# A change to a kernel

A Trainium2 kernel in Tile. Each change is traced through the code before it is run; then its result is given, and at the end why.

## The inputs

From the reference program:

~~~python
D_MODEL = 2048
BATCH = 1
SEQ = 512
DEPTH = 2
DEC_BATCH = 1
DEC_SEQ = 64
PAST_LEN = 128
CHUNK = 64
N_EVEN = (DEPTH + 1) // 2
N_ODD = DEPTH // 2
A_HEADS = 8
A_HEAD_DIM = 128
A_WIDTH = A_HEADS * A_HEAD_DIM
IDX_HEADS = 16
IDX_DIM = 64
IDX_W_SCALE = (IDX_HEADS * IDX_DIM) ** -0.5
TOPK_MAX = 256
A_QBLOCK = 32
N_BUCKETS = 32
MAX_DISTANCE = 128
B_HEAD_DIM = 64
B_WIDTH = D_MODEL
B_HEADS = B_WIDTH // B_HEAD_DIM
B_GROUPS = 4
B_HPG = B_HEADS // B_GROUPS
B_STATE = 128
CONV_W = 4
B_CONV_DIM = B_WIDTH + 2 * B_GROUPS * B_STATE
DT_MIN = 1e-3
DT_MAX = 1e-1
C_HEADS = 16
Q_LORA = 512
KV_LORA = 512
QK_NOPE = 128
QK_ROPE = 64
V_DIM = 128
C_WIDTH = C_HEADS * V_DIM
ROPE_THETA = 10000.0
MLA_SCALE = (QK_NOPE + QK_ROPE) ** -0.5
C_QBLOCK = 128
ALPHA = (2 * DEPTH) ** 0.25
BETA = (8 * DEPTH) ** -0.25
EPS = 1e-5
SPLIT0 = (A_WIDTH, A_WIDTH, A_WIDTH, A_WIDTH, IDX_HEADS * IDX_DIM, IDX_DIM, IDX_HEADS, B_WIDTH, B_CONV_DIM, B_HEADS)
W_IN0 = sum(SPLIT0)
~~~

The reference program's inputs, by name, type and shape:

~~~text
x_prompt: float32 [1, 512, 2048]
x_sample: float32 [1, 64, 2048]
cache_a_k: float32 [1, 1, 128, 8, 128]
cache_a_v: float32 [1, 1, 128, 8, 128]
cache_a_kidx: float32 [1, 1, 128, 64]
state_b_conv: float32 [1, 1, 3, 3072]
state_b_ssm: float32 [1, 1, 32, 64, 128]
cache_c_latent: float32 [1, 1, 128, 512]
cache_c_krope: float32 [1, 1, 128, 64]
t5_bias: float32 [32, 8]
w_in0: float32 [1, 2048, 10352]
w_out0: float32 [1, 3072, 2048]
conv_w: float32 [1, 4, 3072]
conv_b: float32 [1, 3072]
dt_bias: float32 [1, 32]
a_log: float32 [1, 32]
d_skip: float32 [1, 32]
ssm_norm_w: float32 [1, 2048]
ln0_g: float32 [1, 2048]
ln0_b: float32 [1, 2048]
w_in1: float32 [1, 2048, 3136]
q_norm_w: float32 [1, 512]
kv_norm_w: float32 [1, 512]
w_uq: float32 [1, 512, 3072]
w_ukv: float32 [1, 512, 4096]
w_out1: float32 [1, 2048, 2048]
ln1_g: float32 [1, 2048]
ln1_b: float32 [1, 2048]
~~~

## The kernel

This version passes the check below. Parts that the changes do not touch are left out, as marked.

~~~python
import math
from contextlib import ExitStack
import numpy as np
import concourse.bass as bass
import concourse.tile as tile
from concourse import mybir
from concourse._compat import with_exitstack
import concourse._compat as _compat
def _warn_once_fixed(msg, *args, **kwargs):
    kwargs.pop("level", None)
    pass
_compat.warn_once_per_call_stack = _warn_once_fixed
_compat.log.warn_once_per_call_stack = _warn_once_fixed
try:
    import concourse.bass as _b
    _b.log.warn_once_per_call_stack = _warn_once_fixed
except Exception:
    pass
F32 = mybir.dt.float32
F32R = mybir.dt.float32r
I32 = mybir.dt.int32
AF = mybir.ActivationFunctionType
OP = mybir.AluOpType
AX = mybir.AxisListType
PSUM = bass.MemoryType.PSUM
DRAM = bass.MemoryType.DRAM
T = 576
TP = 512
TS = 64
HALF = 288
PAST = 128
NEG = -1e30
SENT = -3.0e38
INVIS = -2.5e38
ALPHA = (2 * 2) ** 0.25
EPS = 1e-5
A_SCALE = 128 ** -0.5
C_SCALE = 192 ** -0.5
IW_SCALE = (16 * 64) ** -0.5
G_ID, G_VIS, G_ONE = 0, 128, 256
G_LN = 384
G_QN = G_LN + 64
G_KVN = G_QN + 4
G_NORM = G_KVN + 4
G_D = G_NORM + 16
GC = G_D + 16
L_TRI, L_CEN, L_UP = 0, 128, 256
L_CW = 384
L_CB = L_CW + 96
L_ST = L_CB + 24
L_DTB = L_ST + 72
L_AL = L_DTB + 32
LC = L_AL + 32
def dram_ap(t, off, ap):
    return bass.AP(tensor=t.tensor, offset=t.offset + off, ap=ap)
@with_exitstack
def tile_step(ctx, tc, io, units, n_units):
    nc = tc.nc
    V, A, PL, PE, SP = nc.vector, nc.scalar, nc.gpsimd, nc.tensor, nc.sync
    gp = ctx.enter_context(tc.tile_pool(name="gp", bufs=1))
    wp = ctx.enter_context(tc.tile_pool(name="wp", bufs=4))
    xp = ctx.enter_context(tc.tile_pool(name="xp", bufs=1))
    sm = ctx.enter_context(tc.tile_pool(name="sm", bufs=4))
    pp = ctx.enter_context(tc.tile_pool(name="pp", bufs=2, space=PSUM))
    dp = ctx.enter_context(tc.tile_pool(name="dp", bufs=1, space=DRAM))
    mixs = dp.tile([24, 128, T], F32, name="mixs")
    ys = dp.tile([16, 128, T], F32, name="ys")
    gts = dp.tile([16, 128, T], F32, name="gts")
    gsc = dp.tile([8, 128, 640], F32, name="gsc")
    rows = dp.tile([2, 32, T], F32, name="rows")
    krs = dp.tile([64, T], F32, name="krs")
    qrs = dp.tile([8, 128, T], F32, name="qrs")
    wts = {}
    def w_load(u):
        if u >= n_units or ("raw", u) in wts:
            return
        off, n = units[u]
        raw = wp.tile([128, 1024], F32, name="wraw", tag="wraw", bufs=2)
        SP.dma_start(raw[:, :n], dram_ap(io["wall"], off, [[n, 128], [1, n]]))
        wts["raw", u] = raw
    def w_split(u):
        if u >= n_units or ("hi", u) in wts:
            return
        w_load(u)
        n = units[u][1]
        raw = wts["raw", u]
        hi = wp.tile([128, 1024], F32R, name="whi", tag="whi")
        lo = wp.tile([128, 1024], F32R, name="wlo", tag="wlo")
        A.copy(hi[:, :n], raw[:, :n])
        V.tensor_sub(lo[:, :n], raw[:, :n], hi[:, :n].bitcast(F32))
        wts["hi", u], wts["lo", u] = hi, lo
        wts["raw", u] = None
    def w_part(u, q, load):
        if ("raw", u) not in wts:
            wts["raw", u] = wp.tile([128, 1024], F32, name="wraw", tag="wraw", bufs=2)
            wts["hi", u] = wp.tile([128, 1024], F32R, name="whi", tag="whi")
            wts["lo", u] = wp.tile([128, 1024], F32R, name="wlo", tag="wlo")
        c = slice(256 * q, 256 * q + 256)
        raw, hi, lo = (wts[a, u] for a in ("raw", "hi", "lo"))
        if load:
            SP.dma_start(raw[:, c], dram_ap(io["wall"], units[u][0] + 256 * q, [[1024, 128], [1, 256]]))
        else:
            A.copy(hi[:, c], raw[:, c])
            V.tensor_sub(lo[:, c], raw[:, c], hi[:, c].bitcast(F32))
    def w_get(u):
        w_split(u)
        w_split(u + 1)
        return wts["hi", u], wts["lo", u]
    def w_ahead(u):
        w_split(u + 2)
        w_load(u + 3)
        w_load(u + 4)
    bg = []
    width = [2]
    def spawn(g):
        bg.append(g)
        return g
    def tick(n=1):
        for _ in range(n):
            for g in list(bg[:width[0]]):
                try:
                    next(g)
                except StopIteration:
                    bg.remove(g)
    def drain():
        while bg:
            tick()
    ucur = [0]
    def take():
        ucur[0] += 1
        return ucur[0] - 1
    def mm3(out, hi, lo, xh, xl, start, stop):
        for a, b, s in ((hi, xh, 0), (hi, xl, 1), (lo, xh, 2)):
            for hf in range(2):
                PE.matmul(out(hf), a, b(hf), start=start and s == 0, stop=stop and s == 2)
    def psd():
        return pp.tile([128, 2, 512], F32, name="pd", tag="d")
    def pss():
        return pp.tile([128, 512], F32, name="ps", tag="s")
    def pst():
        return pp.tile([128, 512], F32, name="pt", tag="t")
    def dense_block(mv, nk, post, m=128):
        ps = psd()
        for u8 in range(nk // 8):
            u = take()
            hi, lo = w_get(u)
            for q in range(2):
                for kk in range(4 * q, 4 * q + 4):
                    k = u8 * 8 + kk
                    xh, xl = mv(k)
                    mm3(lambda hf: ps[:m, hf, :HALF], hi[:, kk * 128:kk * 128 + m], lo[:, kk * 128:kk * 128 + m],
                        lambda hf: xh[:, hf * HALF:(hf + 1) * HALF], lambda hf: xl[:, hf * HALF:(hf + 1) * HALF],
                        k == 0, k == nk - 1)
                if q == 0:
                    w_ahead(u)
                else:
                    wts["hi", u] = wts["lo", u] = None
                if not (q == 1 and u8 == nk // 8 - 1):
                    tick()
        post(ps)
        tick()
    def dense_pair(mv, nk, posts, pre=None):
        pss_ = [psd(), psd()]
        for u8 in range(nk // 8):
            us = [take(), take()]
            ww = []
            for u in us:
                w_split(u)
                ww.append((wts["hi", u], wts["lo", u]))
            w_load(us[1] + 1)
            for kk in range(8):
                k = u8 * 8 + kk
                if pre is not None:
                    pre(k)
                xh, xl = mv(k)
                for ps, (hi, lo) in zip(pss_, ww):
                    mm3(lambda hf: ps[:, hf, :HALF], hi[:, kk * 128:kk * 128 + 128], lo[:, kk * 128:kk * 128 + 128],
                        lambda hf: xh[:, hf * HALF:(hf + 1) * HALF], lambda hf: xl[:, hf * HALF:(hf + 1) * HALF],
                        k == 0, k == nk - 1)
                if kk == 0:
                    w_split(us[1] + 1)
                    w_load(us[1] + 2)
                if kk % 2 == 1 and k < nk - 1:
                    tick()
            for u in us:
                wts["hi", u] = wts["lo", u] = None
        for ps, post in zip(pss_, posts):
            post(ps)
            tick()
    def dense_halves(mv, nk, nb, post, pre=None):
        us = [[0] * (nk // 8) for _ in range(nb)]
        for u8 in range(nk // 8):
            for b in range(nb):
                u = take()
                w_split(u)
                us[b][u8] = u
        pb = [psd() for _ in range(nb)]
        for hf in range(2):
            c = slice(hf * HALF, hf * HALF + HALF)
            for k in range(nk):
                if pre is not None:
                    pre(k, hf)
                x_h, x_l = mv(k)
                w = slice(128 * (k % 8), 128 * (k % 8) + 128)
                for b in range(nb):
                    hi, lo = wts["hi", us[b][k // 8]], wts["lo", us[b][k // 8]]
                    for i, (a, x) in enumerate(((hi, x_h), (hi, x_l), (lo, x_h))):
                        PE.matmul(pb[b][:, hf, :HALF], a[:, w], x[:, c], start=(k == 0 and i == 0),
                                  stop=(k == nk - 1 and i == 2))
                if k % 4 == 3:
                    tick()
            for b in range(nb):
                post(b, hf, pb[b][:, hf, :HALF])
        for b in range(nb):
            for u in us[b]:
                wts["hi", u] = wts["lo", u] = None
    def ev(ps):
        return ps[:, :, :HALF]
    def two(ap):
        return ap.rearrange("p (h n) -> p h n", h=2)
    cg = gp.tile([128, GC], F32, name="cg")
    ident = cg[:, G_ID:G_ID + 128]
    onecol = cg[:, G_ONE:G_ONE + 1]
    def stat_rows(srcs, count, ln, c0, n, outs):
        tiles = [(c, min(128, c0 + n - c)) for c in range(c0, c0 + n, 128)]
        w = len(tiles)
        p = pst()
        for j, s in enumerate(srcs):
            for i, (c, m) in enumerate(tiles):
                PE.matmul(p[:m, j * 8 + i:j * 8 + i + 1], s[:, c:c + m], onecol, start=True, stop=True)
        st = sm.tile([128, 6, 8], F32, name="st", tag="st", bufs=2)
        V.memset(st, 1.0)
        ns = len(srcs)
        last = tiles[-1][1]
        for q1, i0, i1 in ((128, 0, w - 1), (last, w - 1, w)):
            V.tensor_scalar(st[:q1, 0:ns, i0:i1], p[:q1, 0:16].rearrange("p (a b) -> p a b", b=8)[:, :ns, i0:i1],
                            1.0 / count, None, op0=OP.mult)
        x, r, t = st[:, 5, 0:w], st[:, 3, 0:w], st[:, 4, 0:w]
        mean, nm = st[:, 0, 0:w], st[:, 2, 0:w]
        if ln:
            V.tensor_mul(nm, mean, mean)
            V.scalar_tensor_tensor(x, st[:, 1, 0:w], EPS, nm, op0=OP.add, op1=OP.subtract)
            V.tensor_scalar(nm, mean, -1.0, None, op0=OP.mult)
        else:
            V.tensor_scalar(x, mean, EPS, None, op0=OP.add)
        V.tensor_scalar(t.bitcast(I32), x.bitcast(I32), 1, None, op0=OP.logical_shift_right)
        V.tensor_scalar(r.bitcast(I32), t.bitcast(I32), -1, 0x5f3759df, op0=OP.mult, op1=OP.add)
        for _ in range(3):
            V.scalar_tensor_tensor(t, r, -0.5, r, op0=OP.mult, op1=OP.mult)
            V.tensor_mul(t, t, x)
            V.scalar_tensor_tensor(r, t, 1.5, r, op0=OP.add, op1=OP.mult)
        yield
        for v, o in zip((r, nm), outs):
            p1 = pss()
            p2 = pst() if n > 512 else None
            for i, (c, m) in enumerate(tiles):
                d = p1[:, c - c0:c - c0 + m] if i < 4 else p2[:, :m]
                PE.matmul(d, v[:m, i:i + 1].to_broadcast([m, 128]), ident[:m, :m], start=True, stop=True)
            k = min(n, 512)
            A.copy(o[:, c0:c0 + k], p1[:, :k])
            if n > 512:
                V.tensor_copy(o[:, c0 + 512:c0 + n], p2[:, :n - 512])
        yield
    def softmax_parts(big, npt, qk, vn, vs, out, ready=lambda: True):
        S, PT = {}, {}
        for step in range(7):
# ... lines 267 to 269 left out
            if 0 <= j < 5:
                s = S.pop(j)
                p = pst()
                pt = big.tile([128, 512], F32, name="pt", tag="pt", bufs=npt)
# ... lines 274 to 297 left out
    def normalise(s, n, rows_, nm, scale=1.0, src=None):
        sums = sm.tile([128, 2], F32, name="sums", tag="sums")
        A.activation(s[:rows_, :n], (s if src is None else src)[:rows_, :n], AF.Exp, bias=nm[:rows_], scale=scale,
                     accum_out=sums[:rows_, 0:1])
        V.reciprocal(sums[:rows_, 1:2], sums[:rows_, 0:1])
        V.tensor_scalar(s[:rows_, :n], s[:rows_, :n], sums[:rows_, 1:2], None, op0=OP.mult)
    fpool = [tc.alloc_tile_pool(name="fp", bufs=20)]
    lp = tc.alloc_tile_pool(name="lp", bufs=1, side="right")
    def f():
        return fpool[0].tile([128, 584], F32, name="f", tag="f")
    xh = [xp.tile([128, T], F32R, name=f"xh{k}") for k in range(16)]
    xl = [xp.tile([128, T], F32R, name=f"xl{k}") for k in range(16)]
    cl = lp.tile([128, LC], F32, name="cl")
    xraw = {}
    def x_load(k):
        if k < 16:
            xraw[k] = f()
            SP.dma_start(xraw[k][:, :T], io["xT"][k])
    def x_split(k):
        r = xraw.pop(k)
        A.copy(xh[k], r[:, :T])
        V.tensor_sub(xl[k], r[:, :T], xh[k].bitcast(F32))
# ... lines 320 to 327 left out
    fo = io["o"]
    W = {}
# ... lines 330 to 334 left out
    dtn = lp.tile([128, 5, 32], F32, name="dtn")
    ncn = lp.tile([128, 5, 32], F32, name="ncn")
    etl = lp.tile([128, 5, 32], F32, name="etl")
    ela = lp.tile([128, 5, 32], F32, name="ela")
    def post_b0(ps):
# ... lines 340 to 348 left out
        for src, n in ((ikp, 512), (iks, 192)):
            h = lp.tile([128, 512], F32R, name="ikh", tag="xdt", bufs=5)
            l = lp.tile([128, 512], F32R, name="ikl", tag="xdt", bufs=5)
# ... lines 352 to 356 left out
    def small_proj(b):
# ... lines 358 to 376 left out
        A.activation(z, z, AF.Exp, scale=-1.0)
        V.tensor_scalar(w, z, 2.0, None, op0=OP.add)
# ... lines 379 to 384 left out
        V.scalar_tensor_tensor(q, q, 1.0, z, op0=OP.add, op1=OP.mult)
        V.tensor_scalar(w, dtx, 0.0, None, op0=OP.max)
        V.scalar_tensor_tensor(dtn, q, 2.0, w, op0=OP.mult, op1=OP.add)
# ... lines 388 to 394 left out
        for a, (m, dst) in enumerate(((cen, ncn), (up, etl), (one, ela))):
            PE.matmul(p[:, a * 160:a * 160 + 128], m, adt[:, 0:4, :], start=True, stop=True)
            mm = 128 if a == 2 else 64
            PE.matmul(p[:mm, a * 160 + 128:a * 160 + 160], m[:64, :mm], adt[:64, 4, :], start=True, stop=True)
        for a, dst in enumerate((ncn, etl, ela)):
            for rr, c0, c1 in ((128, 0, 4), (128 if a == 2 else 64, 4, 5)):
                A.activation(dst[:rr, c0:c1],
                             p[:rr, a * 160:(a + 1) * 160].rearrange("p (i c) -> p i c", c=32)[:, c0:c1],
                             AF.Copy if a == 0 else AF.Exp, scale=-1.0 if a == 0 else 1.0)
        yield
        for a, m in enumerate((cen, tri)):
            p, p2 = pss(), pst()
            for i in range(4):
                PE.matmul(p[:32, i * 128:(i + 1) * 128], adt[:, i, :], m, start=True, stop=True)
            PE.matmul(p2[:32, 0:64], adt[:64, 4, :], m[:64, :64], start=True, stop=True)
            r = f()
            fn = AF.Copy if a == 0 else AF.Exp
# ... lines 412 to 415 left out
    def idx_pair(j, iq):
        for par in range(2):
            h = 2 * j + par
            pr = slice(64 * par, 64 * par + 64)
            for i in (1, 2, 3):
                n = 128 * (i + 1)
                p = pss()
                qs = slice(i * 128, (i + 1) * 128)
                PE.matmul(p[:, :n], iq[par][:, qs], ikh[0][:, 0:n], start=True, stop=False)
                PE.matmul(p[:, :n], iq[par][pr, qs], ikl[0][pr, 0:n], start=False, stop=True)
                parts = [(p[:, :n], W[i][:, :n], iwn[:, i, h:h + 1])]
                if i == 1:
                    PE.matmul(p[:64, 256:448], iq[par][:, 512:576], ikh[1][:, 0:192], start=True, stop=False)
                    PE.matmul(p[:64, 256:448], iq[par][pr, 512:576], ikl[1][pr, 0:192], start=False, stop=True)
                    parts.append((p[:64, 256:448], W[1][:64, 256:448], iwn[:64, 4, h:h + 1]))
                r = f()
                for src, dst, w in parts:
# ... lines 433 to 438 left out
                yield
        idx_done.append(j)
    idx_done = []
    def topk():
# ... lines 443 to 447 left out
        for s, n in jobs:
            pr = s.shape[0]
            for r in range(n):
                m8 = sm.tile([128, 8], F32, name="m8", tag="m8", bufs=2)
# ... lines 452 to 456 left out
            yield
        topk_done.append(1)
    topk_done = []
    def t5_prep():
# ... lines 461 to 465 left out
        for h in range(8):
            p, p2 = pss(), pst()
            col = e2[:32, 128 + h:129 + h].to_broadcast([32, 128])
            PE.matmul(p, col, e1[:32, 0:512], start=True, stop=True)
            PE.matmul(p2[:, 0:128], col, e2[:32, 0:128], start=True, stop=True)
            r, r2 = f(), f()
            V.tensor_copy(r[:, 0:512], p)
# ... lines 473 to 475 left out
            yield
    mvx = lambda k: (xh[k], xl[k])
    iqs = {}
    def post_iq(j):
        def post(ps):
# ... lines 481 to 483 left out
            X_ = []
            for par in range(2):
                x = lp.tile([128, T], F32R, name="iqx", tag="RG"[par], bufs=2)
                a, b = (slice(0, 64), slice(64, 128))[::1 if par == 0 else -1]
                pv = ps[a, :, :HALF]
                A.copy(two(x[a]), pv)
                V.tensor_sub(two(x[b]), pv, two(x[a].bitcast(F32)))
                X_.append(x)
            spawn(idx_pair(j, X_))
            if j == 7:
                spawn(topk())
        return post
    def pre_x(k):
        if k < 8 and k % 2 == 0:
            for u in range(2):
                w_part(u, k // 2, False)
        x_split(k)
        x_load(k + 8)
    dense_pair(mvx, 16, [post_b0, post_iq(0)], pre=pre_x)
    spawn(t5_prep())
    width[0] = 2
    for j in range(1, 8):
        dense_block(mvx, 16, post_iq(j))
        tick()
    bco = lp.tile([128, 24, 2, 3], F32, name="bco")
    X = {}
    def post_conv(cb, key):
        def post(ps):
            raw = f()
            PL.memset(raw[:, 0:3], 0.0)
            PL.tensor_scalar(raw[:, 515:518], cl[:, L_ST + 3 * cb:L_ST + 3 * cb + 3], 1.0, None, op0=OP.mult)
            A.copy(raw[:, 3:291], ps[:, 0, 0:288])
            A.copy(raw[:, 291:515], ps[:, 1, 0:224])
            A.copy(raw[:, 518:582], ps[:, 1, 224:288])
            PL.tensor_scalar(bco[:, cb, 0, :], raw[:, 512:515], 1.0, None, op0=OP.mult)
            PL.tensor_scalar(bco[:, cb, 1, :], raw[:, 579:582], 1.0, None, op0=OP.mult)
            acc = f()
            a = acc[:, :579]
# ... lines 522 to 530 left out
    cw2 = lp.tile([128, 120], F32, name="cw2")
    V.tensor_scalar(cw2, cl[:, L_CW:L_CW + 120], 0.5, None, op0=OP.mult)
    cw, cbias = cw2[:, 0:96], cw2[:, 96:120]
    def silu_from(ps, dst=None):
        zh, th = f(), f()
        A.activation(two(zh[:, :T]), ev(ps), AF.Copy, scale=0.5)
        A.activation(th[:, :T], zh[:, :T], AF.Tanh)
        V.scalar_tensor_tensor(zh[:, :T], th[:, :T], 1.0, zh[:, :T], op0=OP.add, op1=OP.mult)
        return zh
    def post_z(key):
        def post(ps):
            X[key] = silu_from(ps)
        return post
    def hslot():
        return lp.tile([128, 512], F32, name="hst", tag="hst", bufs=5)
    def ssd(g):
        B_, C_ = X.pop(("B", g)), X.pop(("C", g))
        col = lambda i: slice(128 * i, 128 * i + 128) if i < 4 else slice(515, 579)
        hs0 = hslot()
        SP.dma_start(hs0, io["ssm"][:, 512 * g:512 * g + 512])
        cbm = lp.tile([128, 576], F32, name="cbm", tag="cbm", bufs=1)
        tri = cl[:, L_TRI:L_TRI + 128]
        p, p2 = pss(), pst()
        for i in range(4):
            PE.matmul(p[:, i * 128:(i + 1) * 128], B_[:, col(i)], C_[:, col(i)], start=True, stop=True)
        PE.matmul(p2[:64, 0:64], B_[:, col(4)], C_[:, col(4)], start=True, stop=True)
        V.tensor_mul(cbm[:, 0:512].rearrange("p (i n) -> p i n", n=128), p.rearrange("p (i n) -> p i n", n=128),
                     tri[:, None, :].to_broadcast([128, 4, 128]))
        V.tensor_mul(cbm[:64, 512:576], p2[:64, 0:64], tri[:64, :64])
        yield
        bn = lp.tile([128, 640], F32, name="bn", tag="bn", bufs=1)
# ... lines 562 to 567 left out
        yield
        hsl = slice(8 * g, 8 * g + 8)
        v8 = lambda ap: ap.rearrange("p (h d) -> p h d", d=64)
        xdt = []
        for i in range(5):
# ... lines 573 to 576 left out
            xd = lp.tile([128, 512], F32, name="xdt", tag="xdt", bufs=5)
            V.tensor_mul(v8(xd[:m]), v8(p[:m]), dtn[:m, i, hsl].unsqueeze(2).to_broadcast([m, 8, 64]))
            xdt.append(xd)
            yield
        hst = {4: hs0}
        for i in (4, 0, 1, 2, 3):
            m = 128 if i < 4 else 64
            x2 = lp.tile([128, 512], F32, name="tmp", tag="tmp", bufs=2)
            PL.tensor_mul(v8(x2[:m]), v8(xdt[i][:m]), etl[:m, i, hsl].unsqueeze(2).to_broadcast([m, 8, 64]))
            yield
            p = pss()
            PE.matmul(p, bn[:m, i * 128:(i + 1) * 128], x2[:m], start=True, stop=True)
            hn = hslot()
            if i == 0:
                A.copy(hn, p)
            else:
                h0 = hst[4] if i == 4 else hst[i]
                PL.tensor_mul(v8(hn), v8(h0), ela[:, i, hsl].unsqueeze(2).to_broadcast([128, 8, 64]))
                V.tensor_add(hn, hn, p)
            if i in (3, 4):
                SP.dma_start(fo["ssm"][0 if i == 3 else 1, :, 512 * g:512 * g + 512], hn)
            else:
                hst[i + 1] = hn
# ... lines 600 to 602 left out
        for j in range(4):
            G_ = []
            ea = lp.tile([128, T], F32, name="ea", tag="ea", bufs=1)
# ... lines 606 to 608 left out
            for par in range(2):
                h = 8 * g + 2 * j + par
                R = lp.tile([128, T], F32, name="R", tag="R", bufs=2)
                SP.dma_start(R, dram_ap(rows[0], h * T, [[0, 128], [1, T]]))
                G = lp.tile([128, T], F32, name="G", tag="G", bufs=2)
                for i in range(5):
                    m = 128 if i < 4 else 64
                    cs = slice(128 * i, 128 * i + m)
                    V.tensor_scalar(G[:m, cs], R[:m, cs], ncn[:m, i, h:h + 1], 0.0, op0=OP.add, op1=OP.min)
                A.activation(G[:, 0:512], G[:, 0:512], AF.Exp)
                A.activation(G[:64, 512:576], G[:64, 512:576], AF.Exp)
                V.tensor_mul(G[:, 0:512], G[:, 0:512], cbm[:, 0:512])
                V.tensor_mul(G[:64, 512:576], G[:64, 512:576], cbm[:64, 512:576])
                G_.append(G)
            xt = X.pop(("x", g, j))
            xd = lp.tile([128, T], F32, name="tmp", tag="tmp", bufs=2)
            dcol = cg[:, G_D + 4 * g + j:G_D + 4 * g + j + 1]
            PL.tensor_scalar(xd[:, 0:512], xt[:, 0:512], dcol, None, op0=OP.mult)
            PL.tensor_scalar(xd[:, 512:576], xt[:, 515:579], dcol, None, op0=OP.mult)
            yield
            pa, pi = pss(), pst()
            for i in range(4):
                for par in range(2):
                    PE.matmul(pa[64 * par:64 * par + 64, 128 * i:128 * i + 128],
                              xdt[i][:, 128 * j + 64 * par:128 * j + 64 * par + 64],
                              G_[par][:, 128 * i:128 * i + 128], start=True, stop=True)
            for par in range(2):
                PE.matmul(pi[64 * par:64 * par + 64, 448:512],
                          xdt[4][:64, 128 * j + 64 * par:128 * j + 64 * par + 64],
                          G_[par][:64, 512:576], start=True, stop=True)
            for i in range(1, 5):
                m = 128 if i < 4 else 64
                PE.matmul(pi[:, 128 * (i - 1):128 * (i - 1) + m], hst[i][:, 128 * j:128 * j + 128], C_[:, col(i)],
                          start=True, stop=True)
            y = f()
            V.tensor_add(y[:, 0:512], pa, xd[:, 0:512])
            V.tensor_add(y[:, 512:576], pi[:, 448:512], xd[:, 512:576])
            t1 = lp.tile([128, 448], F32, name="tmp", tag="tmp", bufs=2)
            V.tensor_mul(t1, pi[:, 0:448], ea[:, 128:576])
            PL.tensor_add(y[:, 128:576], y[:, 128:576], t1)
            while ("z", g, j) not in X:
                yield
            zt = X.pop(("z", g, j))
            PL.tensor_mul(y[:, :T], y[:, :T], zt[:, :T])
            if sqs is None:
                sqs = f()
                A.activation(sqs[:, :T], y[:, :T], AF.Square)
            else:
                sq = f()
                A.activation(sq[:, :T], y[:, :T], AF.Square)
                PL.tensor_add(sqs[:, :T], sqs[:, :T], sq[:, :T])
            ys_[j] = y
            yield
        rb = f()
        rg = stat_rows([sqs], 512, False, 0, T, [rb])
        next(rg)
        yield
        next(rg)
        for j in range(4):
            y = ys_[j]
            nw = cg[:, G_NORM + 4 * g + j:G_NORM + 4 * g + j + 1]
            V.scalar_tensor_tensor(y[:, :T], y[:, :T], nw, rb[:, :T], op0=OP.mult, op1=OP.mult)
            SP.dma_start(mixs[4 * g + j], y[:, :T])
        yield
    width[0] = 2
    for g in range(4):
        dense_block(mvx, 16, post_conv(16 + g, ("B", g)))
        dense_block(mvx, 16, post_conv(20 + g, ("C", g)))
        for j in range(4):
            dense_block(mvx, 16, post_conv(4 * g + j, ("x", g, j)))
        if g == 3:
            SP.dma_start(fo["bconv"], bco)
        spawn(ssd(g))
        for j in range(4):
            dense_block(mvx, 16, post_z(("z", g, j)))
    ATT = {}
    def post_a(kind, h):
        def post(ps):
            if kind == "g":
                ATT["g", h] = silu_from(ps)
                return
            t = f()
            A.copy(two(t[:, :T]), ev(ps))
            ATT[kind, h] = t
            if kind == "k":
                SP.dma_start(fo["ak"][h], t[:, :T])
            if kind == "v":
                SP.dma_start(fo["av"][h], t[:, :T])
        return post
    def attn_a(h, ap_):
        assert topk_done
        q, k, v = (ATT.pop((c, h)) for c in "qkv")
        ck = ap_.tile([128, 128], F32, name="ck", tag="ck", bufs=2)
        cv = ap_.tile([128, 128], F32, name="cv", tag="cv", bufs=2)
# ... lines 703 to 706 left out
        BM = [f(), f(), f()]
        PL.tensor_add(BM[2][:, 0:512], Th[:, 0:512], W[3][:, 0:512])
        PL.tensor_add(BM[1][:, 0:384], Th[:, 128:512], W[2][:, 0:384])
        PL.tensor_add(BM[0][:, 0:256], Th[:, 256:512], W[1][:, 0:256])
        PL.tensor_add(BM[0][:64, 256:448], Th[:64, 256:448], W[1][:64, 256:448])
        PL.tensor_add(BM[1][:, 384:512], Th[:, 384:512], cg[:, G_VIS:G_VIS + 128])
        bias = {0: BM[1][:, 384:512], 1: BM[0][:, 0:256], 2: BM[1][:, 0:384], 3: BM[2][:, 0:512], 4: BM[0][:64, 256:448]}
        p, p2 = pss(), pst()
        for i in range(4):
# ... lines 716 to 719 left out
        vs = ap_.tile([64, 128], F32, name="vs", tag="vs", bufs=2)
        A.copy(vs, p2[:64, 0:128])
        yield
        def qk(i):
            p = pss()
            if i < 4:
                n, r = 128 * (i + 1), 128
                PE.matmul(p[:, :n], q[:, i * 128:(i + 1) * 128], k[:, 0:n], start=True, stop=True)
            else:
                n, r = 192, 64
                PE.matmul(p[:64, 0:128], q[:, 512:576], ck, start=True, stop=True)
                PE.matmul(p[:64, 128:192], q[:, 512:576], k[:, 512:576], start=True, stop=True)
            s = f()
            V.scalar_tensor_tensor(s[:r, :n], p[:r, :n], A_SCALE, bias[i], op0=OP.mult, op1=OP.add)
            nm = sm.tile([128, 1], F32, name="nm", tag="nm")
            V.tensor_reduce(nm[:r], s[:r, :n], axis=AX.X, op=OP.max, negate=True)
            normalise(s, n, r, nm)
            return s
        def out(j, o):
            g = ATT["g", h]
            c = slice(128 * j, 128 * j + 128) if j < 4 else slice(512, 576)
            V.tensor_mul(g[:, c], o, g[:, c])
            if j == 4:
                ATT.pop(("g", h))
                SP.dma_start(mixs[16 + h], g[:, :T])
        for _ in softmax_parts(ap_, 4, qk, lambda kt: vn[:, kt * 128:(kt + 1) * 128],
# ... lines 746 to 752 left out
    for kind, h in order:
        dense_block(mvx, 16, post_a(kind, h))
        if kind == "v":
            if ap_ is None:
                drain()
                lp.release()
                ap_ = tc.alloc_tile_pool(name="apool", bufs=1, side="right", reuse_waits="tile")
            spawn(attn_a(h, ap_))
    ar = []
    arp = []
    mraw = {}
    def m_load(k):
        if k < 24 and k not in mraw:
            mraw[k] = f()
            SP.dma_start(mraw[k][:, :T], mixs[k])
    def pre_m(k):
        if k == 16:
            drain()
            for i in W:
                W[i] = None
            ap_.release()
            arp.append(tc.alloc_tile_pool(name="arp", bufs=1, side="right", reuse_waits="tile"))
            ar.extend(arp[0].tile([128, T if a < 8 else 704], F32R, name=f"ar{a}") for a in range(16))
        m_load(k)
        if k != 15:
            m_load(k + 1)
        r = mraw.pop(k)
        h, l = mvm(k)
        A.copy(h[:, :T], r[:, :T])
        V.tensor_sub(l[:, :T], r[:, :T], h[:, :T].bitcast(F32))
    def mvm(k):
        return (xh[k], xl[k]) if k < 16 else (ar[k - 16][:, :T], ar[k - 8][:, :T])
    Y, XR = {}, {}
    S12 = []
    def res_load(o, src):
        if o < 16 and o not in XR:
            XR[o] = f()
            SP.dma_start(XR[o][:, :T], src[o])
            if src is ys:
                c = G_LN + 16 + o
                A.activation(XR[o][:, :T], XR[o][:, :T], AF.Identity, bias=cg[:, c:c + 1])
    def post_out(o, src):
        def post(ps, c=slice(0, T), eng=PL):
            if o not in Y:
                res_load(o, src)
                Y[o] = f()
            x, y = XR[o], Y[o]
            n = c.stop - c.start
            v = two if n == T else (lambda ap: ap)
            V.scalar_tensor_tensor(v(y[:, c]), v(x[:, c]), ALPHA, ev(ps) if n == T else ps, op0=OP.mult, op1=OP.add)
            if not S12:
                S12.extend([f(), f()])
                A.copy(S12[0][:, :T], y[:, :T])
                A.activation(S12[1][:, :T], y[:, :T], AF.Square)
            else:
                A.activation(x[:, c], y[:, c], AF.Square)
                eng.tensor_add(S12[0][:, c], S12[0][:, c], y[:, c])
                eng.tensor_add(S12[1][:, c], S12[1][:, c], x[:, c])
            if c.stop == T:
                XR[o] = None
            if 1 < o + 1 < 16:
                res_load(o + 1, src)
        return post
    def ln_stats(hf):
        if not LNR:
            LNR.extend([f(), f()])
        g = stat_rows(S12, 2048, True, hf * HALF, HALF, LNR)
        next(g)
        next(g)
    def ln_tile(o, hf, lc, eng):
        y = Y[o][:, hf * HALF:hf * HALF + HALF]
        rb, nm = (r[:, hf * HALF:hf * HALF + HALF] for r in LNR)
        eng.tensor_add(y, y, nm)
        c = G_LN + 32 * lc + o
        V.scalar_tensor_tensor(y, y, cg[:, c:c + 1], rb, op0=OP.mult, op1=OP.mult)
        return y, cg[:, c + 16:c + 17]
    def out_last(o0):
        posts = {}
        def post(b, hf, ps):
            o = o0 + b
            if o not in posts:
                posts[o] = post_out(o, o_src[0])
            posts[o](ps, slice(hf * HALF, hf * HALF + HALF), V)
            if o == 15:
                ln_stats(hf)
        return post
    LNR = []
    o_src = [io["xT"]]
    dense_pair(mvm, 24, [post_out(0, io["xT"]), post_out(1, io["xT"])], pre=pre_m)
    for o in range(2, 15):
        dense_block(mvm, 24, post_out(o, io["xT"]))
    dense_halves(mvm, 24, 1, out_last(15))
    S12.clear()
    ready = [0]
    def ln0_tile(o, hf):
        t, b = ln_tile(o, hf, 0, V if o % 4 == 3 else PL)
        c = slice(hf * HALF, hf * HALF + HALF)
        A.activation(xh[o][:, c], t, AF.Identity, bias=b)
        V.scalar_tensor_tensor(xl[o][:, c], t, b, xh[o][:, c].bitcast(F32), op0=OP.add, op1=OP.subtract)
        if hf == 1:
            SP.dma_start(ys[o], Y[o][:, :T])
    def pre_y(k, hf):
        while ready[0] < 16 * hf + min(16, k + 3):
            ln0_tile(ready[0] % 16, ready[0] // 16)
            ready[0] += 1
    CQ = {}
    def post_c(kind, j):
        def post(ps):
            t = f()
            A.copy(two(t[:, :T]), ev(ps))
            CQ[kind, j] = t
            if j == 3:
                spawn(c_norm(kind))
        return post
    def c_norm(kind):
        ts_ = [CQ.pop((kind, j)) for j in range(4)]
        s = f()
        A.activation(s[:, :T], ts_[0][:, :T], AF.Square)
        for j in range(1, 4):
            q = f()
            A.activation(q[:, :T], ts_[j][:, :T], AF.Square)
            PL.tensor_add(s[:, :T], s[:, :T], q[:, :T])
        yield
        yield
        rb = f()
        rg = stat_rows([s], 512, False, 0, T, [rb])
        next(rg)
        yield
        next(rg)
        yield
        for j in range(4):
            t = ts_[j]
            c = (G_QN if kind == "q" else G_KVN) + j
            V.scalar_tensor_tensor(t[:, :T], t[:, :T], cg[:, c:c + 1], rb[:, :T], op0=OP.mult, op1=OP.mult)
            if kind == "q":
                h, l = ar[j], ar[4 + j]
                A.copy(h[:, :T], t[:, :T])
                V.tensor_sub(l[:, :T], t[:, :T], h[:, :T].bitcast(F32))
            else:
                SP.dma_start(fo["lat"][j], t[:, :T])
                h, l = ar[8 + j], ar[12 + j]
                p = f()
                SP.dma_start(p[:, 0:128], io["latp"][j])
                for d0, d1, src in ((0, 512, t[:, 0:512]), (640, 704, t[:, 512:576]), (512, 640, p[:, 0:128])):
                    A.copy(h[:, d0:d1], src)
                    V.tensor_sub(l[:, d0:d1], src, h[:, d0:d1].bitcast(F32))
            yield
    def swap_halves(dst, src, n):
        for b in range(0, n, 64):
            SP.dma_start(dst[b:b + 32, :T], src[b + 32:b + 64, :T])
            SP.dma_start(dst[b + 32:b + 64, :T], src[b:b + 32, :T])
    ropet = []
    def rope(t, sw, n):
        if not ropet:
            for a in range(2):
                ropet.append(f())
                SP.dma_start(ropet[a][:, :T], io["rope"][:, a])
        PL.tensor_mul(sw[:n, :T], sw[:n, :T], ropet[1][:n, :T])
        V.tensor_mul(t[:n, :T], t[:n, :T], ropet[0][:n, :T])
        V.tensor_add(t[:n, :T], t[:n, :T], sw[:n, :T])
    def post_kr(ps):
        t, sw = f(), f()
        A.copy(two(t[:64, :T]), ev(ps)[:64])
        swap_halves(sw, t, 64)
        rope(t, sw, 64)
        SP.dma_start(fo["krope"], t[:64, :T])
        SP.dma_start(krs, t[:64, :T])
    def post_gate(j):
        def post(ps):
            g = silu_from(ps)
            SP.dma_start(gts[j], g[:, :T])
        return post
    cq01 = [f(), f()]
    def post_c01(b, hf, ps):
        A.copy(cq01[b][:, hf * HALF:hf * HALF + HALF], ps)
        CQ["q", b] = cq01[b]
    dense_halves(mvx, 16, 2, post_c01, pre=pre_y)
    Y.clear()
    LNR.clear()
    for j in (2, 3):
        dense_block(mvx, 16, post_c("q", j))
    for j in range(4):
        dense_block(mvx, 16, post_c("kv", j))
    dense_block(mvx, 16, post_kr, m=64)
    for j in range(16):
        dense_block(mvx, 16, post_gate(j))
    cqh, cql, lah, lal = ar[0:4], ar[4:8], ar[8:12], ar[12:16]
    def half_unit(ps, hi, lo, base, mh, ml, n):
        for k in range(4):
            w = slice(base + 128 * k, base + 128 * k + 128)
            mm3(lambda hf: ps[:, hf, :n], hi[:, w], lo[:, w],
                lambda hf: mh[k][:, hf * n:(hf + 1) * n], lambda hf: ml[k][:, hf * n:(hf + 1) * n], k == 0, k == 3)
            if k == 1:
                tick()
    for p_ in range(8):
        if p_ % 2 == 0:
            u = take()
            hi, lo = w_get(u)
        ps = psd()
        half_unit(ps, hi, lo, 512 * (p_ % 2), cqh, cql, HALF)
        if p_ % 2 == 0:
            w_ahead(u)
        t, sw = f(), f()
        A.copy(two(t[:, :T]), ev(ps))
        swap_halves(sw, t, 128)
        rope(t, sw, 128)
        SP.dma_start(qrs[p_], t[:, :T])
        tick()
    drain()
    ropet.clear()
    fpool[0].release()
    cp = tc.alloc_tile_pool(name="cp", bufs=2, reuse_waits="tile")
    tok = [(128 * i, 128) for i in range(5)] + [(640, 64)]
    done = {}
    krh = cp.tile([128, 704], F32R, name="krh", bufs=1)
    krl = cp.tile([128, 704], F32R, name="krl", bufs=1)
    for d0, n, src in ((0, 512, krs[:, 0:512]), (512, 128, io["krp"]), (640, 64, krs[:, 512:576])):
        r = cp.tile([128, 512], F32, name="s", tag="s", bufs=2)
        SP.dma_start(r[0:64, :n], src)
        SP.dma_start(r[64:128, :n], src)
        A.copy(krh[:, d0:d0 + n], r[:, :n])
        V.tensor_sub(krl[:, d0:d0 + n], r[:, :n], krh[:, d0:d0 + n].bitcast(F32))
    def attn_c(h, knh, knl, qr, vn):
        par = h % 2
        pr = slice(64 * par, 64 * par + 64)
        vc = slice(128 * par, 128 * par + 128)
        g = cp.tile([128, T], F32, name="gate", tag="gate", bufs=1)
        SP.dma_start(g, gts[h])
        def qk(i):
            p = pss()
            if i < 4:
                n, r, q0, k0 = 128 * (i + 1), 128, 128 * i, 0
            else:
                n, r, q0, k0 = 192, 64, 512, 512
            qs, ks = slice(q0, q0 + r), slice(k0, k0 + n)
            PE.matmul(p[:r, :n], xh[h][:, qs], knh[:, ks], start=True, stop=False)
            PE.matmul(p[:r, :n], xh[h][:, qs], knl[:, ks], start=False, stop=False)
            PE.matmul(p[:r, :n], xl[h][:, qs], knh[:, ks], start=False, stop=False)
            PE.matmul(p[:r, :n], qr[:, qs], krh[:, ks], start=False, stop=False)
            PE.matmul(p[:r, :n], qr[pr, qs], krl[pr, ks], start=False, stop=True)
            if i < 4:
                V.memset(p[0:64, 128 * i + 64:128 * i + 128], NEG)
            nm = sm.tile([128, 2], F32, name="nmc", tag="nmc")
            V.tensor_reduce(nm[:r, 0:1], p[:r, :n], axis=AX.X, op=OP.max)
            V.tensor_scalar(nm[:r, 1:2], nm[:r, 0:1], -C_SCALE, None, op0=OP.mult)
            s = cp.tile([128, 512], F32, name="s", tag="s", bufs=2)
            normalise(s, n, r, nm[:, 1:2], scale=C_SCALE, src=p)
            return s
        def out(j, o):
            c = slice(128 * j, 128 * j + 128) if j < 4 else slice(512, 576)
            V.tensor_mul(g[:, c], o, g[:, c])
            if j == 4:
                A.copy(xh[h], g)
                V.tensor_sub(xl[h], g, xh[h].bitcast(F32))
                done[h] = 1
        for _ in softmax_parts(cp, 2, qk, lambda kt: vn[:, kt, vc],
                               lambda a: vn[:, 4, vc] if a == 0 else vn[:64, 5, vc], out):
            yield
    def need(h):
        while h >= 0 and h not in done:
            tick()
    width[0] = 1
    for pr_ in range(8):
        u = take()
        hi, lo = w_get(u)
        for par in range(2):
            h = 2 * pr_ + par
            ps = psd()
            half_unit(ps, hi, lo, 512 * par, cqh, cql, HALF)
            A.copy(two(xh[h]), ev(ps))
            V.tensor_sub(two(xl[h]), ev(ps), two(xh[h].bitcast(F32)))
            if par == 0:
                w_ahead(u)
            tick()
        t = cp.tile([128, T], F32, name="t", tag="t", bufs=1)
        SP.dma_start(t, qrs[pr_])
        qrx = []
        for par in range(2):
            x = cp.tile([128, T], F32R, name="qrx", tag="qrx", bufs=4)
            a, b = (slice(0, 64), slice(64, 128))[::1 if par == 0 else -1]
            A.copy(x[a], t[a])
            V.tensor_sub(x[b], t[a], x[a].bitcast(F32))
            qrx.append(x)
        u = take()
        hi, lo = w_get(u)
        kns = []
        for par in range(2):
            ps = psd()
            half_unit(ps, hi, lo, 512 * par, lah, lal, 352)
            need(2 * pr_ + par - 2)
            kh = cp.tile([128, 704], F32R, name="knh", tag="knh", bufs=2)
            kl = cp.tile([128, 704], F32R, name="knl", tag="knl", bufs=2)
            A.copy(two(kh), ps[:, :, :352])
            V.tensor_sub(two(kl), ps[:, :, :352], two(kh.bitcast(F32)))
            kns.append((kh, kl))
            if par == 0:
                w_ahead(u)
            tick()
        u = take()
        hi, lo = w_get(u)
        need(2 * pr_ - 3)
        vn = cp.tile([128, 6, 256], F32, name="vn", tag="vn", bufs=2)
        for tt in range(3):
            ps = psd()
            for hf in range(2):
                c0, m = tok[2 * tt + hf]
                for k in range(4):
                    w = slice(256 * k, 256 * k + 256)
                    for s, (a, b) in enumerate(((lah, hi), (lal, hi), (lah, lo))):
                        PE.matmul(ps[:m, hf, :256], a[k][:, c0:c0 + m], b[:, w], start=(k == 0 and s == 0),
                                  stop=(k == 3 and s == 2))
                if tt == 1 and hf == 0:
                    w_ahead(u)
                if hf == 0:
                    tick()
            if tt < 2:
                A.copy(vn[:, 2 * tt:2 * tt + 2], ps[:, :, :256])
            else:
                A.copy(vn[:, 4], ps[:, 0, :256])
                A.copy(vn[:64, 5], ps[:64, 1, :256])
            tick()
        for par in range(2):
            spawn(attn_c(2 * pr_ + par, *kns[par], qrx[par], vn))
    def pre_o(k):
        need(k)
        if k == 15:
            drain()
            cp.release()
            fpool[0] = tc.alloc_tile_pool(name="fq", bufs=20, reuse_waits="tile")
    XR.clear()
    o_src[0] = ys
    dense_pair(mvx, 16, [post_out(0, ys), post_out(1, ys)], pre=pre_o)
    for o in range(2, 14):
        dense_block(mvx, 16, post_out(o, ys))
    dense_halves(mvx, 16, 2, out_last(14))
    for hf in range(2):
        for o in range(16):
            t, b = ln_tile(o, hf, 1, PL if o % 3 == 2 else V)
            A.activation(t, t, AF.Identity, bias=b)
            SP.dma_start(fo["y"][o, :, hf * HALF:hf * HALF + HALF], t)
    fpool[0].release()
    arp[0].release()
_A = 1024
_COLS0 = {"q": 0, "k": _A, "v": 2 * _A, "g": 3 * _A, "iq": 4 * _A, "ik": 5 * _A, "iw": 5 * _A + 64,
          "z": 5 * _A + 80, "x": 5 * _A + 80 + 2048, "dt": 5 * _A + 80 + 2048 + 3072}
def _blk(w, cols):
    b = w[:, cols]
    if b.shape[1] < 128:
        b = np.concatenate([b, np.zeros((b.shape[0], 128 - b.shape[1]), b.dtype)], axis=1)
    return b.reshape(-1, 128, 128)
def _units_of(b):
    return [b[8 * i:8 * i + 8].transpose(1, 0, 2).reshape(128, 1024) for i in range(b.shape[0] // 8)]
def _pack_weights(w_in0, w_out0, w_in1, w_uq, w_ukv, w_out1):
    c = _COLS0
    r = lambda a, n=128: list(range(a, a + n))
    units = []
    def pair(b1, b2):
        for a, b in zip(_units_of(b1), _units_of(b2)):
            units.extend((a, b))
    b0 = _blk(w_in0, r(c["ik"], 64) + r(c["dt"], 32) + r(c["iw"], 16))
    pair(b0, _blk(w_in0, r(c["iq"])))
    for j in range(1, 8):
        units.extend(_units_of(_blk(w_in0, r(c["iq"] + 128 * j))))
    for g in range(4):
        xs = [c["x"] + 2048 + 128 * g, c["x"] + 2560 + 128 * g]
        xs += [c["x"] + 512 * g + 128 * j for j in range(4)] + [c["z"] + 512 * g + 128 * j for j in range(4)]
        for o in xs:
            units.extend(_units_of(_blk(w_in0, r(o))))
    order = []
    for h in range(7):
        order += [("q", h), ("k", h), ("v", h), ("g", h)]
    order = order[:-1] + [("q", 7), ("k", 7), ("v", 7), ("g", 6), ("g", 7)]
    for kind, h in order:
        units.extend(_units_of(_blk(w_in0, r(c[kind] + 128 * h))))
    wo = np.concatenate([w_out0[1024:], w_out0[:1024]], axis=0)
    pair(_blk(wo, r(0)), _blk(wo, r(128)))
    for o in range(2, 16):
        units.extend(_units_of(_blk(wo, r(128 * o))))
    pair(_blk(w_in1, r(0)), _blk(w_in1, r(128)))
    for o in range(2, 8):
        units.extend(_units_of(_blk(w_in1, r(128 * o))))
    units.extend(_units_of(_blk(w_in1, r(1024, 64))))
    for o in range(16):
        units.extend(_units_of(_blk(w_in1, r(1088 + 128 * o))))
    half = lambda w, cols: w[:, cols].reshape(4, 128, -1).transpose(1, 0, 2).reshape(128, -1)
    qr = [half(w_uq, sum((r(192 * h + 128, 64) for h in (2 * p, 2 * p + 1)), [])) for p in range(8)]
    for p in range(0, 8, 2):
        units.append(np.concatenate(qr[p:p + 2], axis=1))
    for p in range(8):
        hs = (2 * p, 2 * p + 1)
        units.append(np.concatenate([half(w_uq, r(192 * h)) for h in hs], axis=1))
        units.append(np.concatenate([half(w_ukv, r(256 * h)) for h in hs], axis=1))
        units.append(half(w_ukv, sum((r(256 * h + 128) for h in hs), [])))
    pair(_blk(w_out1, r(0)), _blk(w_out1, r(128)))
    for o in range(2, 14):
        units.extend(_units_of(_blk(w_out1, r(128 * o))))
    pair(_blk(w_out1, r(128 * 14)), _blk(w_out1, r(128 * 15)))
    table, off = [], 0
    for u in units:
        table.append((off, u.shape[1]))
        off += u.size
    return np.concatenate([u.reshape(-1) for u in units]), table
def _bucket(rel):
    n = abs(rel)
    b = n if n < 8 else 7 + sum(n >= t for t in (8, 12, 16, 23, 32, 46, 64, 91))
    return b + (16 if rel < 0 else 0)
def _layout(i):
# ... lines 1160 to 1170 left out
    vis = np.where((idx[:, None] < 64) & (idx[None, :] >= 64), f32(NEG), f32(0)).astype(f32)
    a["cg"] = np.concatenate([ident, vis, np.ones((128, 128), f32), col(i["ln0_g"][0]), col(i["ln0_b"][0]),
                              col(i["ln1_g"][0]), col(i["ln1_b"][0]), col(i["q_norm_w"][0]), col(i["kv_norm_w"][0]),
                              col(i["ssm_norm_w"][0]), col(np.repeat(i["d_skip"][0], 64))], axis=1)
# ... lines 1175 to 1197 left out
_OUTS = {"y": (16, 128, T), "ak": (8, 128, T), "av": (8, 128, T), "kidx": (64, T), "bconv": (128, 24, 2, 3),
         "ssm": (2, 128, 2048), "lat": (4, 128, T), "krope": (64, T)}
def _unlayout(r):
    c = np.ascontiguousarray
    def both(a, shape):
        a = a.reshape(-1, T).T
        return c(a[:TP]).reshape((TP,) + shape), c(a[TP:]).reshape((TS,) + shape)
    yp, ys = both(r["y"], (2048,))
    kp, ks = both(r["ak"], (8, 128))
    vp, vs = both(r["av"], (8, 128))
# ... lines 1208 to 1212 left out
    n = lambda a: a[None, None]
    return (yp[None], ys[None], n(kp), n(ks), n(vp), n(vs), n(ip), n(is_), n(bc[0]), n(bc[1]), n(sm[0]), n(sm[1]),
            n(lp), n(ls), n(rp), n(rs))
def kernel(**inputs):
# ... lines 1217 to 1222 left out
    io = {k: nc.dram_tensor(f"in_{k}", v.shape, _mybir.dt.from_np(v.dtype), kind="ExternalInput").ap()
          for k, v in arrays.items()}
    io["o"] = {k: nc.dram_tensor(f"out_{k}", s, F32, kind="ExternalOutput").ap() for k, s in _OUTS.items()}
    with _tile.TileContext(nc, schedule_with_timeline_sim=True) as tc:
        tile_step(tc, io, table, len(table))
    r = _run(nc, [{f"in_{k}": v for k, v in arrays.items()}], core_ids=[0])
    return _unlayout({k: np.asarray(r.results[0][f"out_{k}"]) for k in _OUTS})
~~~

## The check

Each version is built for the chip and then run in the instruction-level simulator with its race detector on. The run must end, and the outputs must be finite and agree with the reference within bounds. A version can fail by a data race, a semaphore race, a deadlock, NaN or inf, wrong values, a read of memory that it has not written, or a refusal by the build. The simulator fills memory that was never written with NaN and refuses most reads of bytes that still belong to an earlier tile. Tile gives a tile its slot at its first write; tiles of one tag take their slots in the order in which the code first writes them, while other ready work may be reordered; a deadlock over slots is found when the kernel is built.

## Change 1, to the kernel above

~~~diff
--- before.py
+++ after.py
@@ -815,7 +815,8 @@
         return post
     def ln_stats(hf):
         if not LNR:
-            LNR.extend([f(), f()])
+            arp.append(tc.alloc_tile_pool(name="lnp", bufs=1, side="right", reuse_waits="tile"))
+            LNR.extend(arp[1].tile([128, T], F32, name=f"lnr{j}") for j in range(2))
         g = stat_rows(S12, 2048, True, hf * HALF, HALF, LNR)
         next(g)
         next(g)
@@ -929,6 +930,7 @@
     dense_halves(mvx, 16, 2, post_c01, pre=pre_y)
     Y.clear()
     LNR.clear()
+    arp.pop().release()
     for j in (2, 3):
         dense_block(mvx, 16, post_c("q", j))
     for j in range(4):
@@ -1078,18 +1080,62 @@
         if k == 15:
             drain()
             cp.release()
-            fpool[0] = tc.alloc_tile_pool(name="fq", bufs=20, reuse_waits="tile")
+            fpool[0] = tc.alloc_tile_pool(name="fq", bufs=22, reuse_waits="tile")
     XR.clear()
     o_src[0] = ys
     dense_pair(mvx, 16, [post_out(0, ys), post_out(1, ys)], pre=pre_o)
     for o in range(2, 14):
         dense_block(mvx, 16, post_out(o, ys))
-    dense_halves(mvx, 16, 2, out_last(14))
-    for hf in range(2):
+    us = [[0, 0], [0, 0]]
+    for u8 in range(2):
+        for b in range(2):
+            us[b][u8] = take()
+            w_split(us[b][u8])
+    LNR.extend([f(), f()])
+    with tc.manual_schedule():
+        pb = [psd(), psd()]
+        posts = [post_out(14, ys), post_out(15, ys)]
+        def mm_half(hf, k0, k1):
+            c = slice(hf * HALF, hf * HALF + HALF)
+            for k in range(k0, k1):
+                w = slice(128 * (k % 8), 128 * (k % 8) + 128)
+                for b in range(2):
+                    hi, lo = wts["hi", us[b][k // 8]], wts["lo", us[b][k // 8]]
+                    for i, (m, x) in enumerate(((hi, xh[k]), (hi, xl[k]), (lo, xh[k]))):
+                        PE.matmul(pb[b][:, hf, :HALF], m[:, w], x[:, c], start=(k == 0 and i == 0),
+                                  stop=(k == 15 and i == 2))
+        def sums(hf):
+            for b in range(2):
+                posts[b](pb[b][:, hf, :HALF], slice(hf * HALF, hf * HALF + HALF), V)
+        def norm(hf, o):
+            c = slice(hf * HALF, hf * HALF + HALF)
+            y = Y[o][:, c]
+            eng = PL if o % 3 == 2 else V
+            eng.tensor_add(y, y, LNR[1][:, c])
+            eng.tensor_mul(y, y, LNR[0][:, c])
+            j = G_LN + 32 + o
+            A.activation(y, y, AF.Identity, scale=cg[:, j:j + 1], bias=cg[:, j + 16:j + 17])
+            SP.dma_start(fo["y"][o, :, c], y)
+        mm_half(0, 0, 16)
+        sums(0)
+        st0 = stat_rows(S12, 2048, True, 0, HALF, LNR)
+        mm_half(1, 0, 3)
+        next(st0)
+        mm_half(1, 3, 8)
+        next(st0)
+        mm_half(1, 8, 16)
+        for o in range(8):
+            norm(0, o)
+        sums(1)
+        st1 = stat_rows(S12, 2048, True, HALF, HALF, LNR)
+        for o in range(8, 11):
+            norm(0, o)
+        next(st1)
+        next(st1)
+        for o in range(11, 16):
+            norm(0, o)
         for o in range(16):
-            t, b = ln_tile(o, hf, 1, PL if o % 3 == 2 else V)
-            A.activation(t, t, AF.Identity, bias=b)
-            SP.dma_start(fo["y"][o, :, hf * HALF:hf * HALF + HALF], t)
+            norm(1, o)
     fpool[0].release()
     arp[0].release()
 _A = 1024
~~~

### Trace

1. Hunks in order.
   - `ln_stats`: the two LNR tiles move from tag "f" to a new right-side pool "lnp", appended to `arp` and read as `arp[1]`, 2 × [128,576] F32.
   - After layer 1's first `dense_halves`: `arp.pop().release()`.
   - `pre_o`: pool "fq" goes from 20 to 22 slots.
   - Tail: `dense_halves`/`ln_tile` are replaced by a hand-ordered block under `tc.manual_schedule()`. It uses two "d" PSUM tiles, four weight units, tags "s", "t" and "st", LNR from "fq", and `norm` on V or PL, then A, then SP.

2. Pool bookkeeping: does `arp[1]` exist when read? `arp` gets its first entry in `pre_m(16)`, long before output block 15. The first `ln_stats(0)` appends lnp at index 1. `ln_stats(1)` finds LNR non-empty and skips. The pop returns lnp, which is the newest right-side pool, so the stack order holds. `arp[0].release()` at the end still finds arp. The names lnr0 and lnr1 follow the pattern of ar0..ar15, one tile each.

3. Is lnp released while a reader is still to be written? `pre_y` runs `while ready[0] < 16 * hf + min(16, k + 3)`. At hf=0, k=0 it emits 3 tiles, and by k=13 it has 16. At hf=1, k=13 it reaches 32. All `ln0_tile` reads of LNR are therefore emitted before `LNR.clear()` and the pop. Later users of those bytes are cp and fq, both with `reuse_waits="tile"`.

4. Space, in bytes per partition. cg is 488×4 = 1952. wp is 2×4096 + 4×4096 + 4×4096 = 40960. xp is 32×2304 = 73728. The printed sm tags, each slot rounded to 32, are st 384, m8 64, sums 128, nm 128, nmc 128, giving 832. The sum is 117472. arp is 8×2304 + 8×2816 = 40960.
   - With fp (20×2336 = 46720) and lnp (4608): 209760.
   - With fq (22×2336 = 51392): 117472 + 40960 + 51392 = 209824.
   
   The Trainium skill's SBUF page gives 224 KiB less 16 KiB of descriptor scratch, about 208 KiB. The margins are about 3,000 bytes each, so both fit on the printed tags.

5. Slots of "f" in the tail: a fixed order cannot run later work to free a slot, so is 22 enough? First writes run: ..., Y13, XR14 (loaded by post 13), Y14, XR15, Y15, LNR0, LNR1. When LNR is first written in `next(st0)` the live tiles are Y (16), S12 (2), XR14 and XR15 (both still needed by `sums(1)`), and LNR (2). That makes 22, exactly the pool. XR0..XR13 have had their last accessor in earlier posts. No new "f" tile is taken afterwards: `sums(1)` finds 14 and 15 in Y and key 15 in XR. With 20 slots this order would stall; the third hunk closes it.

6. The other tags. `pb` takes both "d" slots (2 banks each), after blocks 12 and 13 have been read out; nothing else takes "d". Each `stat_rows` takes one "t", two "s" in succession, and one of the two "st" slots; n=288 makes `p2` None. The four weight units fill the four whi/wlo slots, as blocks finish with theirs. No later unit is loaded, so leaving `wts` set holds nothing up.

7. Weight order: `us[b][u8] = take()` with u8 outside and b inside gives b14u0, b15u0, b14u1, b15u1. `_pack_weights` ends with `pair(...14, ...15)`, which interleaves the same way. k=0 reads `us[b][0]` columns 0:128, k=7 reads 896:1024, and k=8 reads `us[b][1]` columns 0:128. This matches.

8. Accumulation: half 0 runs k=0..15; half 1 runs 0..2, 3..7, 8..15. Start is set only at k=0, i=0 and stop at k=15, i=2, once per bank. Could the half-1 start disturb half 0? The page on PSUM says the first matmul clears bits over its own 2 KiB bank; `[:, hf, :]` is 512 fp32, so each half has its own bank. V reading bank 0 while PE writes bank 1 is not a collision either.

9. The interposed `stat_rows` matmuls between k=2 and k=3 and between k=7 and k=8 write "t" and "s" banks, so the open half-1 groups keep their bits.

10. Do the statistics read complete sums? `sums(0)` adds y and y² for blocks 14 and 15 into S12 columns 0:288, and only then does `next(st0)` read columns 0:128, 128:256, 256:288. Blocks 0..13 added all 576 columns earlier. `sums(1)` touches 288:576 and precedes `next(st1)`. The generator bodies start at the first `next`, so creating `st0` before `mm_half(1, 0, 3)` reads nothing.

11. Posts by hand: `posts[0]`, hf=0: XR14 is present, Y14 is created, x columns 0:288 are overwritten by the Square, and XR15 is loaded. `posts[1]`, hf=0: Y15 is created. At hf=1 both use 288:576 of x, still unmodified, and `c.stop == T` then drops XR. The PSUM operand is one per V instruction.

12. `norm`: `zip((r, nm), outs)` makes LNR[0] the reciprocal deviation and LNR[1] minus the mean. y + LNR[1], then × LNR[0], then A gives scale·y + bias with columns G_LN+32+o and +16. The old form was (y+nm)·g·rb, then + b with c = G_LN+32·1+o, so the formula is the same. The ScalarE page allows a [128,1] pointer for both scale and bias. PL sees SBUF operands only. Successive PL instructions keep each core on its own 16 partitions.

13. Coverage: half 0 goes through o = 0..7, 8..10, 11..15; half 1 through 0..15. `norm(0, 0)` follows the second `next(st0)`, which writes LNR[:, 0:288]; `norm(1, ·)` follows the second `next(st1)`, which writes 288:576. No read of an unwritten column arises. Y14/Y15 half-1 writes are on columns disjoint from `norm(0, 14)`.

14. Removed ticks: `drain()` in `pre_o(15)` empties `bg`, and `post_out` spawns nothing. Nothing is left unrun.

15. `manual_schedule` itself: it is taken to keep each engine's instructions in program order. Every producer in the block stands before its consumer in the code, so a fixed program order has no cycle, and slots suffice by steps 5 and 6.

16. Forecast: no fault found. The riskiest new access is the first write of LNR inside the fixed order with XR14 and XR15 still held; `bufs=22` closes it exactly. The remaining doubt is the builder's handling of the manual block. The run should pass.

Verdict before the run: it passes the check (chance of passing: 82 in 100).

### Result

The version passed the check.

## Why change 1 passed

A near version deadlocked:

~~~text
DeadlockException: Deadlock detected!
Tile f_24638 (needed by I-24830, InstTensorCopy from kernel.py::260) is waiting for a slot of tag 'f' (without tag= or offset=, a tile's tag is its name) of pool 'fq' (bufs=20); all of that tag's slots are held by f_23201, f_23203, f_23204, f_23210, f_23335, f_23452, f_23569, f_23686, f_23803, f_23920, f_24037, f_24154, f_24271, f_24388, f_24505, f_24622, f_24627, f_24740, f_24745, f_24748.
If the tiles on a line above must be live at the same time, raise bufs= for their tag or give some of them another tag.
  line 1270, in kernel: with _tile.TileContext(nc, schedule_with_timeline_sim=True) as tc:
~~~

From that version to this one:

~~~diff
--- before.py
+++ after.py
@@ -816,5 +816,6 @@
     def ln_stats(hf):
         if not LNR:
-            LNR.extend([f(), f()])
+            arp.append(tc.alloc_tile_pool(name="lnp", bufs=1, side="right", reuse_waits="tile"))
+            LNR.extend(arp[1].tile([128, T], F32, name=f"lnr{j}") for j in range(2))
         g = stat_rows(S12, 2048, True, hf * HALF, HALF, LNR)
         next(g)
@@ -930,4 +931,5 @@
     Y.clear()
     LNR.clear()
+    arp.pop().release()
     for j in (2, 3):
         dense_block(mvx, 16, post_c("q", j))
@@ -1079,5 +1081,5 @@
             drain()
             cp.release()
-            fpool[0] = tc.alloc_tile_pool(name="fq", bufs=20, reuse_waits="tile")
+            fpool[0] = tc.alloc_tile_pool(name="fq", bufs=22, reuse_waits="tile")
     XR.clear()
     o_src[0] = ys
~~~

The place most likely to break is slot count. Under `tc.manual_schedule()` the code order appears to be fixed, and `next(st0)` makes the first write to `LNR` before `sums(1)`, the last reader of XR14 and XR15. At that write, tag "f" of pool "fq" must hold 16 Y tiles, 2 S12 tiles, XR14, XR15 and 2 LNR tiles: 22. `fpool[0] = tc.alloc_tile_pool(name="fq", bufs=22, reuse_waits="tile")` gives exactly that.

The near version had `bufs=20`. Its message lists 20 held tiles and one more, needed by an InstTensorCopy; likely this is `A.copy(o[:, c0:c0 + k], p1[:, :k])` in `stat_rows` writing `LNR[0]`. The slots it needs come free only after `sums(1)`, which stands later in the fixed order. The rule, that live tiles of a tag must not exceed `bufs`, comes from the message.

The kernel before the change also has 20 slots and makes `LNR` before half 1. It passed, likely because without the manual block Tile could run the half-1 posts first and release XR14 and XR15.

The other two hunks touch only layer 0's LNR tiles, in pool "lnp". They do not reach "fq".

On a chip. No chip run of this version is shown, and a pass in the simulator leaves that open.

The trace in hindsight. Step 5 decided it: it counted 22 live tiles against 22 slots and said 20 would stall, which the near version's message confirms with its 20 holders. The space sums recount to 209760 and 209824 bytes against about 208 KiB, but they cover the printed tags alone; tags in left-out lines were not counted, and the pass settles that the pools fit. Step 15 rested on a guess, that the manual block keeps program order; the deadlock at 20 agrees with it, and the pass settles that the builder accepts the block. Step 3's claim about which later pools reuse the lnp bytes is not shown by printed addresses; the run met no fault there.

To carry over. When a block is put under a fixed schedule, count the live tiles of each tag at every first write in code order, including tiles whose last reader stands later; a pool that sufficed when Tile could reorder may then be too small.
